# A change to a kernel

A Trainium2 kernel in raw Bass. Each change is traced through the code before it is run; then its result is given, and at the end why.

## The inputs

From the reference program:

~~~python
D_MODEL = 1024
BATCH = 1
SEQ = 256
DEPTH = 2
CHUNK = 64
N_MEM = 256
N_BRANCH = 5
BRANCH_WIDTH = D_MODEL // 2
N_HEADS = 4
HEAD_DIM = BRANCH_WIDTH // N_HEADS
SB_BLOCK = 128
GMLP_BLOCK = 128
GM_GROUPS = 4
CONV_WIDTH = 4
ROPE_BASE = 10000.0
EPS = 1e-6
_first_inputs = first_inputs
_narrow_inputs = first_inputs
XA_HEADS = 4
XA_HD = D_MODEL // XA_HEADS
W_A = D_MODEL
H_A = 8
HD_A = W_A // H_A
CONV_A = 4
C_RG = 8.0
W_B = D_MODEL // 2
POOL_WINDOWS = (2, 4, 8, 16)
G_B = len(POOL_WINDOWS)
HD_B = W_B // G_B
IN_AB = 2 * W_A + W_B
OUT_AB = W_A + W_B
CONV_C = 31
D_FF = 3 * D_MODEL
CONV_F = 3
N_EVEN = (DEPTH + 1) // 2
N_ODD = DEPTH // 2
_drawn_inputs = setup_inputs
def setup_inputs(seed=0):
    out = dict(first_inputs(seed))
    for name, value in second_inputs(seed + 1).items():
        if name != "x":
            out[name + "_2"] = value
    return out
def setup_inputs(seed=0):
    import zlib
    import numpy as np
    out = dict(_drawn_inputs(seed))
    spreads = {}
    factors = {'ab_norm_2': 6.898,
     'a_conv_b_2': 4.79,
     'a_gate_x_b_2': 8.0,
     'a_gate_a_b_2': 8.0,
     'b_group_b_2': 8.0,
     'c_norm_2': 25.709,
     'c_b_pw1_2': 47.451,
     'c_dw_b_2': 36.162,
     'c_ln_g_2': 33.012,
     'c_ln_b_2': 64.0,
     'c_b_pw2_2': 52.904,
     'xa_norm_2': 8.0,
     'xa_mem_norm_2': 8.0,
     'f_norm_2': 4.029,
     'f_dw_b_2': 8.0,
     'final_norm_2': 7.738}
    for name, (base, spread) in spreads.items():
        noise = np.random.default_rng([zlib.crc32(name.encode()), seed]).standard_normal(out[name].shape)
        drawn = base * np.exp(spread * noise) if base else spread * noise
        out[name] = jnp.asarray(drawn.astype(out[name].dtype))
    for name, factor in factors.items():
        out[name] = (out[name] * factor).astype(out[name].dtype)
    return out
~~~

## The kernel

This version passes the check below. Parts that the changes do not touch are left out, as marked.

~~~python
import concourse.bass as bass
import numpy as np
from concourse import mybir
from contextlib import ExitStack
F32 = mybir.dt.float32
F32R = mybir.dt.float32r
I32 = mybir.dt.int32
ACT = mybir.ActivationFunctionType
ALU = mybir.AluOpType
AX = mybir.AxisListType
P = 128
S, D = 256, 1024
NT, KD = S // P, D // P
DEPTH = 2
W = D // 2
H, HD = 4, P
EPS = 1e-6
BIG = 1e30
RAW = 8
SPLIT = 8
BANKS = 8
FF = 3 * D
KF = FF // P
TRI = 3 * P
SBQ, SBK, SBV, SBZ = (i * W for i in range(4))
MLQ, MLK, MLV, MLO, MLZ = (4 * W + i * W for i in range(5))
MLI = 9 * W
MLF = MLI + H
GMU, GMV, GMZ = (MLF + H + i * W for i in range(3))
RTQ, RTK, RTV, RTZ = (GMZ + W + i * W for i in range(4))
XAQ, XAZ = RTZ + W, RTZ + 2 * W
GATE = XAZ + W
C_ID, C_TRI, C_LKM, C_NB, C_MLN, C_GMM = 0, 128, 256, 640, 1024, 1152
C_DEC, C_INV, C_ONE = 1280, 2304, 2368
C_ALL = 2496
# ... lines 36 to 40 left out
    for at, inner, valid, other in ((C_LKM, -1.0, 0.0, -1.0), (C_NB, 0.0, -BIG, 0.0)):
# ... lines 42 to 48 left out
        at = C_DEC + 2 * P * h
# ... lines 50 to 54 left out
def windows():
    t = np.arange(1, S + 1)
    return np.tile(np.concatenate([1.0 / np.minimum(t, 2 ** (g + 1)) for g in range(4)]).astype(np.float32), (P, 1))
class Count:
    def __init__(self, known, now):
        self.known, self.marks, self.n, self.now = known, {}, 0, now
        self.split = 0
        self.unit = 0
    @property
    def stage(self):
        return self.now[0]
    def enter(self, stage):
        self.now[0] = stage
    def __call__(self, *names):
        self.n += 1
        for name in names:
            assert (self.stage, name) not in self.marks, name
            self.marks[self.stage, name] = self.n
            self.marks["split", self.stage, name] = self.split
            self.marks["unit", self.stage, name] = self.unit
        return 1
    def at(self, name, stage=None):
        return self.known[stage or self.stage, name] if self.known else 1
    def split_at(self, name, stage=None):
        return self.known["split", stage or self.stage, name] if self.known else 0
    def unit_at(self, name, stage=None):
        return self.known["unit", stage or self.stage, name] if self.known else 0
    def has(self, name, stage):
        return self.known is not None and (stage, name) in self.known
def build(nc, A, out, known):
    kn = known or [None] * 4
    now = [None]
    PC, SC, VC, GC = (Count(kn[i], now) for i in range(4))
    ctx = ExitStack()
    with ctx:
        def sb(name, shape, dt=F32):
            return ctx.enter_context(nc.sbuf_tensor(name, shape, dt))
        def sem(name):
            return ctx.enter_context(nc.semaphore(name))
        xs = sb("x_tokens", [P, NT, D])
        h_hi = sb("h_hi", [P, KD, S], F32R)
        h_lo = sb("h_lo", [P, KD, S], F32R)
        memT = sb("mem_features", [P, KD, S])
        with nc.sbuf_tensor("weights_lo", [P, RAW, 1024], F32R) as low_of_raw:
            w_lo = low_of_raw
        raw = sb("weights_raw", [P, RAW, 1024])
        w_hi = sb("weights_hi", [P, SPLIT, 1024], F32R)
        with nc.sbuf_tensor("arena_parts", [P, 24, 1024], F32R) as parts_of_arena:
            arr = parts_of_arena
        arena = sb("arena", [P, 24, 1024])
        with nc.sbuf_tensor("constants_parts", [P, C_ALL], F32R) as parts_of_constants:
            mask_r = parts_of_constants[:, C_MLN:C_MLN + P]
        cst = sb("constants_sb", [P, C_ALL])
        wsT = sb("spatial_weights", [P, 4, P])
        with nc.sbuf_tensor("ident_parts", [P, P], F32R) as over_rows:
            ident_r = over_rows
        rows = sb("vector_rows", [P, P])
        rows2 = sb("vector_rows_2", [P, 6 * P])
        cols = sb("vector_columns", [P, 104])
        cols2 = sb("vector_columns_2", [P, 616])
        brow = sb("row_vectors", [P, 2048])
        trig = sb("cos_sin", [P, 2, NT, 64])
        pos_i = sb("positions_int", [P, NT], I32)
        pos_f = sb("positions_float", [P, NT])
        bif = sb("gate_biases", [32 + H, DEPTH])
        gr = arena[0:H, 23, :].rearrange("p (r s) -> p r s", s=S)
        gr_hl = arr[0:H, 22, 0:2 * S].rearrange("p (r s) -> p r s", s=S)
        st = sb("statistics", [P, 16, 8])
        bst = sb("bn_statistics", [P, 8])
        lam = sb("lambda_columns", [P, 4, 8])
        epsc = sb("eps_column", [P, 1])
        ps = [ctx.enter_context(nc.psum_tensor(f"bank{i}", [P, 512], F32)) for i in range(BANKS)]
        pe_done, act_done, vec_done, pool_done = (sem(n) for n in ("pe_done", "act_done", "vec_done", "pool_done"))
        raw_full = [sem(f"raw{i}_full") for i in range(RAW)]
        hi_done, lo_done = sem("hi_done"), sem("lo_done")
        ident_in, const_in, x0_in, x1_in, mem_in = (sem(n) for n in ("ident_in", "const_in", "x0_in", "x1_in", "mem_in"))
        gain_in, pos_in, bif_in, rows_in, rows2_in, mem2_in = (sem(n) for n in ("gain_in", "pos_in", "bif_in", "rows_in", "rows2_in", "mem2_in"))
        brow_in, win_in, out_done = (sem(n) for n in ("brow_in", "win_in", "out_done"))
        def sec(i, n=1):
            return arena[:, i:i + n, :].rearrange("p a n -> p (a n)")
        def tok(i):
            return arena[:, i, :].rearrange("p (t n) -> p t n", t=NT)
        def tok4(i):
            return arena[:, i, :].rearrange("p (t h n) -> p t h n", t=NT, h=H)
        def feat(i, n=1):
            return sec(i, n).rearrange("p (j s) -> p j s", s=S)
        def featr(i, n=1):
            return arr[:, i:i + n, :].rearrange("p a (j s) -> p (a j) s", s=S)
        def rows_of(i, n=2):
            return sec(i, n).rearrange("p (t n) -> p t n", t=NT)
        def con(at, n=P):
            return cst[:, at:at + n]
        def values_one(t):
            return arena[:, (8, 21)[t], 0:H * (HD + 1)].rearrange("p (h n) -> p h n", h=H)
        def summed(b):
            return b[:, 0:2 * (HD + 1)].rearrange("p (h n) -> p h n", h=2)
        ident, ones = con(C_ID), con(C_ONE)
        junk = wsT[:, :, :].rearrange("p g q -> p (g q)")
        H_HL = (h_hi, h_lo)
        M_HL = {"L0": (featr(17, 2), featr(19, 2)), "L1": (featr(13, 2), featr(15, 2)),
                "X": (featr(4, 2), featr(6, 2))}
        Y_HL = [(featr(18), featr(23)), (featr(0), featr(1))]
        YB_HL = (featr(13), featr(14))
        F_HL = [(featr(8), featr(10)), (featr(9), featr(11))]
        def two(*names):
            return [(n, i) for n in names for i in range(2)]
        def four(*names):
            return [(n, i) for n in names for i in range(4)]
        def pick(name, *at):
            return [(name, i) for i in at]
        CONV_PE = (5, 7, 6)
        SHARED, KEPT = 7, 19
        CONV_DVE, CONV_POOL = ((0, 1), (2, 4)), 3
        DIAG = {5: (18, 20), 6: (8, 10), 7: (14, 22)}
        def diag(ft, d):
            return sec(DIAG[ft][d // 16], 2)[:, d % 16 * P:(d % 16 + 1) * P]
        GATES = lambda b: two(f"yT{b}") + four(f"gate{b}", f"up{b}")
        ORDER = {}
# ... lines 173 to 189 left out
        HELD = {"sbw": "sbs"}
        PLACE, BEFORE = {}, {}
# ... lines 192 to 212 left out
        def pieces(prev):
            return [(n, t) for t in range(NT) for n in range(2)] if prev[0] == "L" else [(n, t) for n in range(2) for t in range(NT)]
        def bank(C, name, i=0):
            return ps[PLACE[C.stage, name, i]]
        def halves(b):
            return b[:, :].rearrange("p (j s) -> p j s", j=2)
        def quarters(b):
            return b[:, :].rearrange("p (h n) -> p h n", h=4)
        def weight_order():
            got = []
            def kmaj(name, lead):
                ap = A[name]
                for i in lead:
                    ap = ap[i]
                return ap.rearrange("(k p) n -> p k n", p=P)
            def col(name, lead, c, us=(0, 1, 2, 3)):
                ap = kmaj(name, lead)
                got.extend((True, ap[:, 2 * u:2 * u + 2, c:c + W]) for u in us)
            def quarter(name, lead, c):
                ap = kmaj(name, lead)
                got.extend((True, ap[:, 4 * u:4 * u + 4, c:c + S]) for u in range(2))
            def crossed(name, lead):
                for us in ((0, 1), (2, 3)):
                    for n in range(2):
                        col(name, lead, n * W, us)
            def plain(ap):
                got.append((False, ap))
            def win(l, *at):
                for c in at:
                    col("w_in", (l,), c)
            def chunk(name, lead, j):
                for n in range(2):
                    col(name, lead, n * W, (2 * j, 2 * j + 1))
# ... lines 246 to 267 left out
            def heads(name):
                return A[name][0].rearrange("h i j -> i h j")
# ... lines 270 to 305 left out
        UNITS = weight_order()
        SPLITS = [n for n, (s, _) in enumerate(UNITS) if s]
        NTH = {n: q for q, n in enumerate(SPLITS)}
        def width(n):
            src = UNITS[n][1]
            return src.shape[1] * src.shape[2]
        def spread(half):
            return half.rearrange("p (k c m) -> p k c m", k=KD, c=2)[:, :, :, 0:H]
        def gate_columns(n):
            return raw[:, n % RAW, 0:KD * 2 * H].rearrange("p (k c m) -> p k c m", k=KD, c=2)
        def splitter(C, emit):
            def up_to(n):
                while C.split < min(n, len(SPLITS)):
                    emit(C.split, SPLITS[C.split])
                    C.split += 1
            def for_tile(name, i, stage=None):
                n, u = PC.split_at((name, i), stage), PC.unit_at((name, i), stage)
                while 0 < n < len(SPLITS) and SPLITS[n] < u + RAW - 2 and (n < SPLIT or SPLITS[n - SPLIT] < u - 1):
                    n += 1
                up_to(n)
            def past(name, i, more, stage=None):
                if known:
                    up_to(PC.split_at((name, i), stage) + more)
# ... lines 329 to 331 left out
        def _(sp):
            for t, s in enumerate((x0_in, x1_in)):
                sp.dma_start(xs[:, t, :], A["x"][0][t * P:(t + 1) * P, :]).then_inc(s, 16)
            sp.dma_start(cst[:, 0:P], A["constants"][:, 0:P]).then_inc(ident_in, 16)
            for n, (split, src) in enumerate(UNITS):
                r = n % RAW
                if n == RAW:
                    sp.dma_start(cst[:, P:C_ALL], A["constants"][:, P:C_ALL]).then_inc(const_in, 16)
                if n >= RAW:
                    sp.wait_ge(pe_done, PC.at(n - RAW, "unit"))
                k, m = src.shape[1], src.shape[2]
                dst = raw[:, r, 0:k * m].rearrange("p (k m) -> p k m", k=k)
                if m < 64:
                    with nc.allow_non_contiguous_dma(reason="eight gate columns"):
                        sp.dma_start(dst, src).then_inc(raw_full[r], 16)
                else:
                    sp.dma_start(dst, src).then_inc(raw_full[r], 16)
            sp.wait_ge(vec_done, VC.at("final0", "end"))
            sp.dma_start(out[0][0:P, :], rows_of(0)[:, 0, :]).then_inc(out_done, 16)
            sp.wait_ge(act_done, SC.at("half", "end"))
            sp.dma_start(out[0][P:S, 0:W], rows_of(0)[:, 1, 0:W]).then_inc(out_done, 16)
            sp.wait_ge(vec_done, VC.at("final1", "end"))
            sp.dma_start(out[0][P:S, W:D], rows_of(0)[:, 1, W:D]).then_inc(out_done, 16)
            sp.wait_ge(out_done, 48)
        @block.gpsimd
        def _(pool):
            GC.enter("L0")
            nc.gpsimd.memset(epsc[:, :], EPS).then_inc(pool_done, GC("eps"))
            r128 = "(r c) -> r c"
            gain_rows = A["norm_pre"][0].rearrange(r128, c=P)
            pool.dma_start(rows2[0:8, 0:P], gain_rows).then_inc(gain_in, 16)
            for l in range(DEPTH):
                for src, r0, n in ((A["norm_pre"][l].rearrange(r128, c=P), 0, 8),
                                   (A["mem_norm"][l].rearrange(r128, c=P), 8, 8),
                                   (A["conv_q"][l].rearrange("k (r c) -> (k r) c", c=P), 16, 16),
                                   (A["conv_k"][l].rearrange("k (r c) -> (k r) c", c=P), 32, 16),
                                   (A["gm_bs"][l], 48, 4)):
                    pool.dma_start(rows[52 * l + r0:52 * l + r0 + n, :], src).then_inc(rows_in, 16)
            for n, name in enumerate(("b_igate", "b_fgate")):
                for l in range(DEPTH):
                    with nc.allow_non_contiguous_dma(reason="one bias per partition"):
                        pool.dma_start(bif[32 * n:32 * n + H, l:l + 1], A[name][l].rearrange("(h a) -> h a", a=1)).then_inc(bif_in, 16)
            pool.dma_start(arena[:, 6:8, :], A["mem"][0].rearrange("(t p) d -> p t d", p=P)).then_inc(mem_in, 16)
            with nc.allow_non_contiguous_dma(reason="one position per partition"):
                pool.dma_start(pos_i[:, :], A["positions"][0].rearrange("(t p) -> p t", p=P)).then_inc(pos_in, 16)
            def layer_rows(l):
                for name, o, n in (("norm_post", 0, D), ("gm_ln_g", D, W), ("gm_ln_b", D + W, W)):
                    pool.dma_start(brow[:, o:o + n], A[name][l].rearrange("(a n) -> a n", a=1).to_broadcast([P, n]))\
                        .then_inc(brow_in, 16)
            layer_rows(0)
            R = lambda t: rows2[:, t * P:(t + 1) * P]
            todo = []
            def put(t, r, ap):
                todo.append((R(t)[r:r + ap.shape[0], :], ap))
# ... lines 386 to 401 left out
            for l in range(DEPTH):
# ... lines 403 to 408 left out
                assert at == 120
            pool.wait_ge(pe_done, PC.at(("cols", 0), "L0"))
            for dst, src in todo:
                pool.dma_start(dst, src).then_inc(rows2_in, 16)
            assert len(todo) * 16 == ROWS2
            for l in range(DEPTH):
                GC.enter(f"L{l}")
                if l:
                    pool.wait_ge(pe_done, PC.at(("up4", 3), "L0"))
                    pool.dma_start(arena[:, 17:19, :], A["mem_2"][0].rearrange("(t p) d -> p t d", p=P)).then_inc(mem2_in, 16)
                    pool.wait_ge(vec_done, VC.at("res", "L0"))
                    layer_rows(1)
                pool.wait_ge(act_done, SC.at("mlz"))
                nc.gpsimd.tensor_tensor(sec(10), sec(10), sec(9), ALU.mult).then_inc(pool_done, GC("mloz"))
            pool.wait_ge(pe_done, PC.at(("up4", 3), "L1"))
            pool.dma_start(sec(17), A["windows"]).then_inc(win_in, 16)
            pool.wait_ge(vec_done, VC.at("res", "L1"))
            pool.dma_start(brow[:, 0:D], A["c_b_pw2_2"].to_broadcast([P, D])).then_inc(brow_in, 16)
            def diagonals(ft, ds):
                for d in ds:
                    c = COL_C + 48 + 8 * (30 - d) + ft
                    ins = nc.gpsimd.tensor_scalar(diag(ft, d), ident, cols2[:, c:c + 1], 1.0, ALU.mult, ALU.mult)
                ins.then_inc(pool_done, GC(f"diag{ft}{ds[0]}"))
            pool.dma_start(brow[:, D:2 * D], A["final_norm_2"].rearrange("(a d) -> a d", a=1).to_broadcast([P, D]))\
                .then_inc(brow_in, 16)
# ... lines 434 to 438 left out
            diagonals(6, range(31))
            pool.wait_ge(pe_done, PC.at(("hT", 3)))
            diagonals(7, range(16, KEPT))
            ft = CONV_POOL
# ... lines 443 to 445 left out
            for d in range(1, 31):
                c = COL_C + 48 + 8 * (30 - d) + ft
                nc.gpsimd.tensor_scalar(tap[:, d:S], feat(2, 2)[:, ft, 0:S - d], cols2[:, c:c + 1], 1.0, ALU.mult, ALU.mult)\
                    .then_inc(pool_done, GC())
                pool.wait_ge(pool_done, GC.n)
                nc.gpsimd.tensor_tensor(yp[:, d:S], yp[:, d:S], tap[:, d:S], ALU.add)\
                    .then_inc(pool_done, GC(*([f"dw{ft}"] if d == 30 else [])))
                pool.wait_ge(pool_done, GC.n)
            pool.wait_ge(brow_in, 8 * 16)
            pool.wait_ge(vec_done, VC.at("xn1"))
            for t in range(NT):
                nc.gpsimd.tensor_tensor(xs[:, t, :], xs[:, t, :], brow[:, 0:D], ALU.add).then_inc(pool_done, GC(f"bias{t}"))
        @block.scalar
        def _(act):
            def link(ins, *names):
                ins.then_inc(act_done, SC(*names))
                act.wait_ge(act_done, SC.n)
            def emit(q, n):
                act.wait_ge(raw_full[n % RAW], 16 * (n // RAW + 1))
                if q >= SPLIT:
                    act.wait_ge(pe_done, PC.at(SPLITS[q - SPLIT], "unit"))
                w = width(n)
                if w < W:
                    nc.scalar.activation(spread(w_hi[:, q % SPLIT, 0:W]), gate_columns(n), ACT.Copy).then_inc(hi_done, 1)
                    return
                nc.scalar.activation(w_hi[:, q % SPLIT, 0:w], raw[:, n % RAW, 0:w], ACT.Copy).then_inc(hi_done, 1)
            up_to, for_tile, past = splitter(SC, emit)
            def filled(name, i=0, more=None):
                if more is None:
                    for_tile(name, i)
                else:
                    past(name, i, more)
                act.wait_ge(pe_done, PC.at((name, i)))
                return bank(SC, name, i)
            def after_vec(name, stage=None):
                up_to(VC.split_at(name, stage))
                return VC.at(name, stage)
            def copy(dst, name, i, func=ACT.Copy, *marks, view=None, **kw):
                b = filled(name, i)
                link(nc.scalar.activation(dst, (view(b) if view else b[:, :]), func, **kw), ("free", name, i), *marks)
            def claim(name, i):
                stage, *tile = BEFORE[SC.stage, name, i]
                key = ("free", *tile)
                if VC.has(key, stage):
                    act.wait_ge(vec_done, VC.at(key, stage))
                return bank(SC, name, i)
            def part(dst, name, i, *marks):
                link(nc.scalar.activation(dst, halves(filled(name, i)), ACT.Copy), *marks)
            def log_exp_table():
                act.preload_act_table_set("natural_log_exp_and_others")
            def square(src, name, t, n):
                link(nc.scalar.activation(junk, src, ACT.Square, accum_out=st[:, 8, 2 * t + n:2 * t + n + 1]), f"{name}.ss{n}{t}")
            def root(name, t, stage=None):
                act.wait_ge(vec_done, after_vec(f"{'next' if stage else name}.base{t}", stage))
                link(nc.scalar.activation(st[:, 1, t:t + 1], st[:, 8, 2 * t + 1:2 * t + 2], ACT.Ln, scale=1.0 / D,
                                          bias=st[:, 9, t:t + 1]))
                link(nc.scalar.activation(st[:, 1, t:t + 1], st[:, 1, t:t + 1], ACT.Exp, scale=-0.5), f"{name}.rstd{t}")
            def whole_norm(src, name):
                log_exp_table()
                for t in range(NT):
                    for n in range(2):
                        square(src[:, t, n * 512:(n + 1) * 512], name, t, n)
                for t in range(NT):
                    root(name, t)
            def next_norm(prev):
                log_exp_table()
                for n, t in pieces(prev):
                    if (n, t) == (1, 1):
                        past("o", 3, 2, prev)
                    act.wait_ge(vec_done, after_vec(f"res{n}{t}", prev))
                    square(xs[:, t, n * 512:(n + 1) * 512], "h", t, n)
                    if n:
                        root("h", t, prev)
            def gains(col, c):
                for i in range(4):
                    b = halves(filled("hT", i, 2))
                    for j in range(2):
                        k = 2 * i + j
                        link(nc.scalar.activation(h_hi[:, k, :], b[:, j, :], ACT.Copy, scale=c[:, col + k:col + k + 1]),
                             *(["hT%d" % i] if j else []))
            def mem_gains(dst, col, c):
                for k in range(KD):
                    link(nc.scalar.activation(dst[0][:, k, :], memT[:, k, :], ACT.Copy, scale=c[:, col + k:col + k + 1]),
                         f"n_hi{k}")
            def rms(name, n):
                act.wait_ge(vec_done, after_vec(name + ".ms"))
                link(nc.scalar.activation(st[:, 1, 0:n], st[:, 0, 0:n], ACT.Ln))
                link(nc.scalar.activation(st[:, 1, 0:n], st[:, 1, 0:n], ACT.Exp, scale=-0.5), name + ".rstd")
            def layer(l):
                SC.enter(f"L{l}")
                if l == 0:
                    act.wait_ge(pool_done, GC.at("eps"))
                    log_exp_table()
                    for t, s in enumerate((x0_in, x1_in)):
                        act.wait_ge(s, 16)
                        for n in range(2):
                            square(xs[:, t, n * 512:(n + 1) * 512], "h", t, n)
                    for t in range(NT):
                        root("h", t)
                    copy(cols[:, 0:8], "cols", 0, ACT.Copy, "gain", view=lambda b: b[:, 0:8])
                    up_to(2)
                else:
                    next_norm("L0")
                gains(52 * l, cols)
                if l == 0:
                    copy(cols[:, 8:104], "cols", 1, ACT.Copy, "cols", view=lambda b: b[:, 8:104])
                if l:
                    for i in range(2):
                        copy(feat(4)[:, 2 * i:2 * i + 2, :], "mk", i, ACT.Copy, f"mk{i}", view=halves)
                for i in range(2):
                    copy(feat(0)[:, 2 * i:2 * i + 2, :], "sbq", i, ACT.Copy, f"sbq{i}", view=halves, scale=HD ** -0.5)
                for i in range(2):
                    copy(feat(1)[:, 2 * i:2 * i + 2, :], "sbk", i, ACT.Copy, f"sbk{i}", view=halves)
                log_exp_table()
                act.wait_ge(vec_done, after_vec("mlf"))
                link(nc.scalar.activation(gr[:, 1, :], gr[:, 0, :], ACT.Abs))
                link(nc.scalar.activation(gr[:, 1, :], gr[:, 1, :], ACT.Exp, scale=-1.0))
                link(nc.scalar.activation(gr[:, 1, :], gr[:, 1, :], ACT.Ln, bias=1.0), "mlf.ln")
                if l == 0:
                    act.wait_ge(mem_in, 16)
                    whole_norm(rows_of(6), "mem")
                else:
                    act.wait_ge(mem2_in, 16)
                    whole_norm(rows_of(17), "mem")
                for t in range(NT):
                    copy(tok(2)[:, t, :], "sbv", t, ACT.Copy, f"sbv{t}")
# ... lines 572 to 602 left out
                def taps(n, name, s):
                    for i in range(2):
                        b = halves(filled(name, i))
                        for j in range(2):
                            ft = 2 * i + j
                            c = 52 * l + 16 + 16 * n + 12 + ft
                            link(nc.scalar.activation(feat(s)[:, ft, :], b[:, j, :], ACT.Copy, scale=cols[:, c:c + 1]),
                                 f"{name}.tap{ft}")
# ... lines 611 to 651 left out
                def head_norm(name):
                    log_exp_table()
                    act.wait_ge(vec_done, after_vec(name + ".cen"))
                    act.wait_ge(pool_done, GC.at("mloz"))
                    link(nc.scalar.activation(sec(9), sec(22), ACT.Square), name + ".sq")
                    rms(name, 8)
# ... lines 658 to 686 left out
                def gates(b):
# ... lines 688 to 692 left out
                    elif b == 0:
                        act.wait_ge(pool_done, GC.at("mloz"))
                    else:
                        act.wait_ge(vec_done, after_vec("gmy"))
# ... lines 697 to 772 left out
                def soft(h):
                    act.wait_ge(vec_done, after_vec(f"max{h}"))
                    b = filled("s", h)
                    for t in range(NT):
                        link(nc.scalar.activation(pr[:, h * 512 + t * S:h * 512 + (t + 1) * S], b[:, t * S:(t + 1) * S], ACT.Exp,
                                                  scale=1.0 / 16, bias=st[:, 4, 2 * h + t:2 * h + t + 1],
                                                  accum_out=st[:, 5, 2 * h + t:2 * h + t + 1]),
                             *([("free", "s", h), f"e{h}"] if t else []))
# ... lines 781 to 806 left out
                def high(j):
                    act.wait_ge(vec_done, after_vec(f"h{j}"))
                    link(nc.scalar.activation(F_HL[j % 2][0], feat(j % 2), ACT.Copy), f"h{j}hi")
# ... lines 810 to 878 left out
        def _(dve):
            def link(ins, *names):
                ins.then_inc(vec_done, VC(*names))
                dve.wait_ge(vec_done, VC.n)
            tt, ts, stt = nc.vector.tensor_tensor, nc.vector.tensor_scalar, nc.vector.scalar_tensor_tensor
            def emit(q, n):
                dve.wait_ge(hi_done, q + 1)
                w = width(n)
                if w < W:
                    tt(spread(w_lo[:, n % RAW, W:2 * W]), gate_columns(n), spread(w_hi[:, q % SPLIT, 0:W]).bitcast(F32), ALU.subtract)\
                        .then_inc(lo_done, 1)
                    return
                tt(w_lo[:, n % RAW, 0:w], raw[:, n % RAW, 0:w], w_hi[:, q % SPLIT, 0:w].bitcast(F32), ALU.subtract)\
                    .then_inc(lo_done, 1)
            up_to, for_tile, past = splitter(VC, emit)
            def filled(name, i=0, more=None):
                if more is None:
                    for_tile(name, i)
                else:
                    past(name, i, more)
                dve.wait_ge(pe_done, PC.at((name, i)))
                return bank(VC, name, i)
            def after_act(name, stage=None):
                up_to(SC.split_at(name, stage))
                return SC.at(name, stage)
            def base(name, t, stage=None):
                dve.wait_ge(act_done, after_act(f"{name}.ss0{t}", stage))
                link(ts(st[:, 9, t:t + 1], st[:, 8, 2 * t:2 * t + 1], 1.0 / D, EPS, ALU.mult, ALU.add), f"{'next' if stage else name}.base{t}")
            def normalise(src, dst, name, mark):
                for t in range(NT):
                    dve.wait_ge(act_done, after_act(f"{name}.rstd{t}"))
                    link(ts(dst[:, t, :], src[:, t, :], st[:, 1, t:t + 1], None, ALU.mult), f"{mark}{t}")
            def whole_norm(src, dst, name, mark, based=False):
                if not based:
                    for t in range(NT):
                        base(name, t)
                normalise(src, dst, name, mark)
            def low_part(col, c):
                for i in range(4):
                    b = halves(filled("hT", i, 2))
                    dve.wait_ge(act_done, after_act("hT%d" % i))
                    for j in range(2):
                        k = 2 * i + j
                        link(stt(h_lo[:, k, :], b[:, j, :], c[:, col + k:col + k + 1], h_hi[:, k, :].bitcast(F32),
                                 ALU.mult, ALU.subtract), *([("free", "hT", i), "h_lo%d" % i] if j else []))
            def mem_low(dst, col, c):
                for k in range(KD):
                    dve.wait_ge(act_done, after_act(f"n_hi{k}"))
                    link(stt(dst[1][:, k, :], memT[:, k, :], c[:, col + k:col + k + 1], dst[0][:, k, :].bitcast(F32),
                             ALU.mult, ALU.subtract), *([f"n_lo{k // 2}"] if k % 2 else []))
            def low_of_bank(name, i, hi, lo, waits, *marks):
                b = halves(filled(name, i))
                dve.wait_ge(act_done, after_act(waits))
                link(tt(lo, b, hi.bitcast(F32), ALU.subtract), ("free", name, i), *marks)
            xn = rows_of(22)
            cosv, sinv = (trig[:, a].unsqueeze(2).to_broadcast([P, NT, H, 64]) for a in range(2))
            def angles():
                dve.wait_ge(pos_in, 16)
                dve.wait_ge(const_in, 16)
                link(nc.vector.tensor_copy(pos_f[:, :], pos_i[:, :]))
                ang, n, r = (arena[:, 5, a * 128:(a + 1) * 128].rearrange("p (t n) -> p t n", t=2) for a in range(3))
                cs = arena[:, 4, 0:256].rearrange("p (a t n) -> p a t n", a=2, t=2)
                for t in range(NT):
                    link(ts(ang[:, t, :], con(C_INV, 64), pos_f[:, t:t + 1], None, ALU.mult))
                MAGIC = 1.5 * 2.0 ** 23
# ... lines 944 to 952 left out
                PI = 3.1415925
# ... lines 954 to 956 left out
                link(ts(n, r, float(np.pi), float(-2 * np.pi), ALU.is_gt, ALU.mult))
                link(tt(r, r, n, ALU.add))
                link(ts(cs[:, 0], r, PI, -PI, ALU.min, ALU.max), "trig.in")
            def residual(then):
                for n, t in pieces("X"):
                    if n and not t:
                        for i in range(NT):
                            base("h", i, then)
                        if then == "end":
                            link(tt(rows_of(0)[:, 1, 0:W], xs[:, 1, 0:W], brow[:, D:D + W], ALU.mult), "gained")
                    b = filled("o", 2 * n + t, 2 if n else None)
                    xv = xs[:, t, n * 512:(n + 1) * 512]
                    link(tt(xv, b[:, :], xv, ALU.add), ("free", "o", 2 * n + t), f"res{n}{t}")
            def layer(l):
                VC.enter(f"L{l}")
                whole_norm(xs, xn, "h", "xn", based=l > 0)
                low_part(52 * l, cols)
                b = filled("mlif")
                dve.wait_ge(bif_in, 4 * 16)
                link(ts(gr[:, 0, :], b[32:32 + H, 0:S], bif[32:32 + H, l:l + 1], None, ALU.add), "mlf")
                link(ts(gr[:, 2, :], b[0:H, 0:S], bif[0:H, l:l + 1], None, ALU.add), ("free", "mlif", 0))
                dve.wait_ge(act_done, after_act("mlf.ln"))
                link(stt(gr[:, 0, :], gr[:, 0, :], 0.0, gr[:, 1, :], ALU.min, ALU.subtract))
                link(ts(gr[:, 1, :], gr[:, 0, :], 0.0, 1.0, ALU.mult, ALU.add))
                link(nc.vector.tensor_tensor_scan(gr[:, 3, :], gr[:, 1, :], gr[:, 0, :], 0.0, ALU.mult, ALU.add))
                link(tt(gr[:, 2, :], gr[:, 2, :], gr[:, 3, :], ALU.subtract))
                link(nc.vector.tensor_tensor_scan(gr[:, 1, :], gr[:, 2, :], gr[:, 2, :], 0.0, ALU.max, ALU.max))
                link(ts(gr[:, 0, :], gr[:, 1, :], -1.0, None, ALU.mult))
                link(tt(gr[:, 3, :], gr[:, 0, :], gr[:, 3, :], ALU.subtract), "mlrows")
                link(nc.vector.tensor_copy(gr_hl[:, 0, :], gr[:, 0, :]))
                if l == 0:
                    dve.wait_ge(const_in, 16)
                    link(nc.vector.tensor_copy(ident_r[:, :], ident))
                    link(nc.vector.tensor_copy(mask_r, con(C_MLN)))
                link(tt(gr_hl[:, 1, :], gr[:, 0, :], gr_hl[:, 0, :].bitcast(F32), ALU.subtract), "mlstab")
                m = rows_of(17 if l else 6)
                whole_norm(m, m, "mem", "mem.n")
                if l == 0:
                    angles()
# ... lines 996 to 1047 left out
                def rotary(name, s, d):
                    dve.wait_ge(act_done, after_act(name + "1"))
                    x1, x2 = tok4(s)[:, :, :, 0:64], tok4(s)[:, :, :, 64:128]
                    y1, y2 = tok4(d)[:, :, :, 0:64], tok4(d)[:, :, :, 64:128]
                    t1, t2 = tok4(22)[:, :, :, 0:64], tok4(22)[:, :, :, 64:128]
                    for t in range(NT):
                        link(tt(t1[:, t], x2[:, t], sinv[:, t], ALU.mult))
                        link(tt(y1[:, t], x1[:, t], cosv[:, t], ALU.mult))
                        link(tt(y1[:, t], y1[:, t], t1[:, t], ALU.subtract))
                        link(tt(t2[:, t], x2[:, t], cosv[:, t], ALU.mult))
                        link(tt(y2[:, t], x1[:, t], sinv[:, t], ALU.mult))
                        link(tt(y2[:, t], y2[:, t], t2[:, t], ALU.add), *([name + "r"] if t else []))
                dve.wait_ge(act_done, after_act("trig", "L0"))
                rotary("rtq", 0, 17)
                rotary("rtk", 1, 18)
# ... lines 1063 to 1065 left out
                def head_norm(name, gate):
                    hb = sec(22).rearrange("p (g n) -> p g n", g=8)
                    link(nc.vector.tensor_reduce(st[:, 6, :], hb, AX.X, ALU.add))
                    link(ts(st[:, 6, :], st[:, 6, :], 1.0 / HD, None, ALU.mult))
                    link(tt(hb, hb, st[:, 6, :].unsqueeze(2).to_broadcast([P, 8, HD]), ALU.subtract), name + ".cen")
                    dve.wait_ge(act_done, after_act(name + ".sq"))
                    link(nc.vector.tensor_reduce(st[:, 6, :], sec(9).rearrange("p (g n) -> p g n", g=8), AX.X, ALU.add))
                    link(ts(st[:, 0, :], st[:, 6, :], 1.0 / HD, EPS, ALU.mult, ALU.add), name + ".ms")
                    dve.wait_ge(act_done, after_act(name + ".rstd"))
                    link(tt(hb, hb, st[:, 1, :].unsqueeze(2).to_broadcast([P, 8, HD]), ALU.mult))
                    link(tt(sec(gate), sec(gate), sec(22), ALU.mult), name + ".y")
                for i in range(4):
                    b = summed(filled("mly", i))[:, :, 0:HD]
                    t, h = i // 2, i % 2 * 2
                    link(tt(tok4(22)[:, t, h:h + 2], b, st[:, 2, 2 * i:2 * i + 2].unsqueeze(2).to_broadcast([P, 2, HD]), ALU.mult),
                         ("free", "mly", i))
                dve.wait_ge(pool_done, GC.at("mloz"))
                head_norm("ml", 10)
                for t in range(NT):
# ... lines 1085 to 1089 left out
                for h in range(H):
# ... lines 1091 to 1094 left out
                    link(tt(e[:, S:TRI], b[:, S:TRI], dec[:, 0:P], ALU.mult), f"rtsc{h}", ("free", "rts", h))
                dve.wait_ge(act_done, after_act("gm.rstd"))
                for t in range(NT):
                    link(ts(tok(20)[:, t, :], tok(20)[:, t, :], st[:, 7, 2 * t:2 * t + 1], st[:, 1, t:t + 1], ALU.subtract, ALU.mult))
# ... lines 1099 to 1125 left out
                def y_low(b):
                    hi, lo = Y_HL[b % 2]
                    for i in range(2):
                        low_of_bank(f"yT{b}", i, hi[:, 2 * i:2 * i + 2, :], lo[:, 2 * i:2 * i + 2, :], f"yT{b}hi{i}", f"yT{b}lo{i}")
                def mg_low(*at):
                    for i in at:
                        low_of_bank("mgT", i, h_hi[:, 2 * i:2 * i + 2, :], h_lo[:, 2 * i:2 * i + 2, :], f"mgT{i}", f"mg_lo{i}")
# ... lines 1133 to 1178 left out
                for t in range(NT):
                    dve.wait_ge(act_done, after_act(f"post.rstd{t}"))
                    for n in range(2):
                        if t and n:
# ... lines 1183 to 1248 left out
                def top(h):
                    b = halves(filled("s", h))
                    link(nc.vector.tensor_reduce(st[:, 4, 2 * h:2 * h + 2], b, AX.X, ALU.max))
                    link(ts(st[:, 4, 2 * h:2 * h + 2], st[:, 4, 2 * h:2 * h + 2], -1.0 / 16, None, ALU.mult), f"max{h}")
                def divide(h):
                    dve.wait_ge(act_done, after_act(f"e{h}"))
                    link(nc.vector.reciprocal(st[:, 5, 2 * h:2 * h + 2], st[:, 5, 2 * h:2 * h + 2]))
                    for t in range(NT):
                        v = pr[:, h * 512 + t * S:h * 512 + (t + 1) * S]
                        link(ts(v, v, st[:, 5, 2 * h + t:2 * h + t + 1], None, ALU.mult), *([f"pn{h}"] if t else []))
# ... lines 1259 to 1298 left out
            def glu(i):
                b = halves(filled("ca", i))
                dve.wait_ge(act_done, after_act(f"cb{i}"))
                for j in range(2):
                    ft = 2 * i + j
                    link(stt(feat(2, 2)[:, ft, :], b[:, j, :], cols2[:, COL_C + 8 + ft:COL_C + 9 + ft], feat(0, 2)[:, ft, :],
                             ALU.add, ALU.mult), f"glu{ft}", *([("free", "ca", i)] if j else []))
# ... lines 1306 to 1320 left out
            def first_taps(d):
                past("ca", 0, 4 + d // 4 + (d > 13))
                if d in (13, 24):
                    glu(1 if d == 13 else 2)
            def shared_tap(d):
                if d == KEPT:
                    dve.wait_ge(pe_done, PC.at(("cv", SHARED)))
                c = w0 + 8 * (30 - d) + SHARED
                b = bank(VC, "cv", SHARED)
                stt(b[:, d:S], feat(2, 2)[:, SHARED, 0:S - d], cols2[:, c:c + 1], b[:, d:S], ALU.mult, ALU.add)\
                    .then_inc(vec_done, VC(*([f"cv{SHARED}"] if d == 30 else [])))
                dve.wait_ge(vec_done, VC.n - 1)
            def more_taps(d):
                if d == 4:
                    glu(3)
                if d > 4:
                    past("ca", 3, min(d // 4, SPLIT))
                if d >= KEPT:
                    shared_tap(d)
# ... lines 1340 to 1346 left out
            dve.wait_ge(act_done, after_act(f"cv{SHARED}"))
            dve.wait_ge(pool_done, GC.at(f"dw{CONV_POOL}"))
            for u in range(4):
                at = slice(2 * u, 2 * u + 2)
                link(tt(feat(8, 2)[:, at, :], y[:, at, :], bc, ALU.subtract), f"cen{u}")
            b = filled("var", 0)
            link(ts(row, b[:, 0:S], 1.0 / D, EPS, ALU.mult, ALU.add), ("free", "var", 0), "var")
            dve.wait_ge(act_done, after_act("rstd"))
            for u in range(4):
                at = slice(2 * u, 2 * u + 2)
                link(tt(feat(8, 2)[:, at, :], feat(8, 2)[:, at, :], bc, ALU.mult), f"xhat{u}")
            for u in range(4):
# ... lines 1359 to 1361 left out
                link(tt(h_lo[:, at, :], feat(10, 2)[:, at, :], h_hi[:, at, :].bitcast(F32), ALU.subtract), f"c_lo{u}")
            dve.wait_ge(pool_done, GC.at("bias1"))
            residual("X1")
            cross(1)
# ... lines 1366 to 1372 left out
        def _(pe):
            mm = nc.tensor.matmul
            at = [0]
            ALL = (0, 1, 2, 3)
            def begin(name, i=0):
                before = BEFORE[PC.stage, name, i]
                if before is not None:
                    stage, *tile = before
                    key = ("free", *tile)
                    if SC.has(key, stage):
                        pe.wait_ge(act_done, SC.at(key, stage))
                    elif VC.has(key, stage):
                        pe.wait_ge(vec_done, VC.at(key, stage))
                    else:
                        assert known is None, before
                return bank(PC, name, i)
            def end(ins, name, i=0):
                ins.then_inc(pe_done, PC((name, i)))
# ... lines 1391 to 1403 left out
            def gate_unit():
                n = at[0]
                unit(KD, 2 * H)
                return [x.rearrange("p (k m) -> p k m", k=KD) for x in (w_hi[:, NTH[n] % SPLIT, 0:W], w_lo[:, n % RAW, W:2 * W])]
            def used(ins, *names):
                ins.then_inc(pe_done, PC(*names))
                PC.marks["unit", at[0] - 1] = PC.n
            def passes(w, src):
                return (w[0], src[0]), (w[1], src[0]), (w[0], src[1])
# ... lines 1413 to 1443 left out
            def turn(name, i, src):
                b = halves(begin(name, i))
                for j in range(2):
                    for t in range(NT):
                        ins = nc.tensor.transpose(b[:, j, t * P:(t + 1) * P], src[:, t, (2 * i + j) * P:(2 * i + j + 1) * P], ident)
                end(ins, name, i)
            def norm_T():
                bs = [halves(begin("hT", i)) for i in range(4)]
                for t in range(NT):
                    pe.wait_ge(vec_done, VC.at(f"xn{t}"))
                    for i in range(4):
                        for j in range(2):
                            k = 2 * i + j
                            ins = nc.tensor.transpose(bs[i][:, j, t * P:(t + 1) * P], rows_of(22)[:, t, k * P:(k + 1) * P], ident)
                        if t:
                            end(ins, "hT", i)
            def scores(name, h, q, k):
                b = begin(name, h)
                mm(b[:, 0:S], k[:, h, 0:P], q[:, h, :], start=True, stop=True)
                end(mm(b[:, S:TRI], k[:, h, P:S], q[:, h, P:S], start=False, stop=True, skip_group_check=True), name, h)
            def mix(name, t, w, v):
                b = begin(name, t)
                for h in range(H):
                    o = h * TRI
                    y = b[:, h * HD:(h + 1) * HD]
                    if t == 0:
                        ins = mm(y, w[:, o:o + P], v[:, 0, h * HD:(h + 1) * HD], start=True, stop=True)
                    else:
                        mm(y, w[:, o + P:o + S], v[:, 0, h * HD:(h + 1) * HD], start=True, stop=False)
                        ins = mm(y, w[:, o + S:o + TRI], v[:, 1, h * HD:(h + 1) * HD], start=False, stop=True)
                end(ins, name, t)
            def layer(l):
                PC.enter(f"L{l}")
                if l == 0:
                    pe.wait_ge(ident_in, 16)
                    pe.wait_ge(gain_in, 16)
                    b = begin("cols")
                    end(nc.tensor.transpose(b[:, 0:8], rows2[0:8, 0:P], ident[0:8, 0:8]), "cols")
                else:
                    pe.wait_ge(vec_done, VC.at("n_lo3", "L0"))
                    proj_F("mk", src=M_HL["L1"], us=(0, 1, 2), last=False)
                norm_T()
                if l == 0:
                    pe.wait_ge(rows_in, 10 * 16)
                    b = begin("cols", 1)
                    end(nc.tensor.transpose(b[:, 0:104], rows[0:104, :], ident[0:104, 0:104]), "cols", 1)
                else:
                    proj_F("mk", src=M_HL["L1"], us=(3,), first=False)
                proj_F("sbq", ready="h_lo%d")
                proj_F("sbk")
                w = gate_unit()
                b = begin("mlif")
                for k in range(KD):
                    for n, (wp, sp_) in enumerate(passes(w, H_HL)):
                        ins = mm(b[0:32 + H, 0:S], wp[:, k, 0:32 + H], sp_[:, k, :],
                                 start=k == 0 and n == 0, stop=k == KD - 1 and n == 2)
                used(ins, ("mlif", 0))
# ... lines 1501 to 1608 left out
                YS = [3, 10, 21, 7, 17]
# ... lines 1610 to 1702 left out
                def logits(h):
                    b = halves(begin("s", h))
                    for t in range(NT):
                        for d in range(2):
                            ins = mm(b[:, t, :], q[:, 2 * h + d, t * P:(t + 1) * P], k[:, 2 * h + d, :], start=d == 0, stop=d == 1)
                    end(ins, "s", h)
                def p_T(h):
                    pe.wait_ge(vec_done, VC.at(f"pn{h}"))
                    b = halves(begin("p", h))
                    for m in range(2):
                        for t in range(NT):
                            o = h * 512 + t * S + m * P
                            ins = nc.tensor.transpose(b[:, m, t * P:(t + 1) * P], sec(2, 2)[:, o:o + P], ident)
                    end(ins, "p", h)
                def values(h):
                    pe.wait_ge(act_done, SC.at(f"pT{h}"))
                    b = halves(begin("oT", h))
                    for d in range(2):
                        for m in range(2):
                            c = h * 256 + d * P
                            ins = mm(b[:, d, :], v[:, m, c:c + P], sec(8, 2)[:, h * 512 + m * S:h * 512 + (m + 1) * S],
                                     start=m == 0, stop=m == 1)
                    end(ins, "oT", h)
# ... lines 1726 to 1755 left out
                def down(j):
                    for n in range(2):
                        proj_T("o", 2 * n, src=F_HL[j % 2], us=(0, 1), first=j == 0, last=j == 5, ready=f"h{j}lo")
# ... lines 1759 to 1784 left out
            def mu(*tiles):
                for k in tiles:
# ... lines 1787 to 1790 left out
                    elif k == CONV_POOL:
                        pe.wait_ge(pool_done, GC.at(f"dw{k}"))
                    else:
                        pe.wait_ge(vec_done, VC.at(f"dw{k}"))
# ... lines 1795 to 1800 left out
            for ft in CONV_PE:
                taps = KEPT if ft == SHARED else 31
                pe.wait_ge(pool_done, GC.at("diag716" if ft == SHARED else f"diag{ft}0"))
                pe.wait_ge(vec_done, VC.at(f"glu{ft}"))
                b = begin("cv", ft)
# ... lines 1806 to 1825 left out
COL_AB, COL_C, COL_F = 0, 80, (376, 496)
ROWS2 = 25 * 16
_INS = ["x", "mem", "positions", "norm_pre", "norm_post", "w_in", "b_igate", "b_fgate", "conv_q", "conv_k", "gm_ln_g",
# ... lines 1829 to 1833 left out
def kernel(**inputs):
# ... lines 1835 to 1841 left out
    known, before = None, ()
    while known != before:
        before = known
        nc = _bacc.Bacc("TRN2", target_bir_lowering=False, num_devices=1, dynamic_dma_scratch_size=4096)
        A = {n: nc.dram_tensor(f"in_{n}_dram", arrays[f"in_{n}_dram"].shape,
                               _mybir.dt.from_np(arrays[f"in_{n}_dram"].dtype), kind="ExternalInput").ap()
             for n in _INS + ["constants", "windows"]}
        out = nc.dram_tensor("out_0_dram", (1, S, D), F32, kind="ExternalOutput").ap()
# ... lines 1850 to 1853 left out
~~~

## The check

Each version is built for the chip and then run in the instruction-level simulator with its race detector on. The run must end, and the outputs must be finite and agree with the reference within bounds. A version can fail by a data race, a semaphore race, a deadlock, NaN or inf, wrong values, a read of memory that it has not written, or a refusal by the build. The simulator fills memory that was never written with NaN and refuses most reads of bytes that still belong to an earlier tile.

## Change 1, to the kernel above

~~~diff
--- before.py
+++ after.py
@@ -122,7 +122,7 @@
         st = sb("statistics", [P, 16, 8])
         bst = sb("bn_statistics", [P, 8])
         lam = sb("lambda_columns", [P, 4, 8])
-        epsc = sb("eps_column", [P, 1])
+        epsc = sb("eps_column", [P, 1])[:, :]
         ps = [ctx.enter_context(nc.psum_tensor(f"bank{i}", [P, 512], F32)) for i in range(BANKS)]
         pe_done, act_done, vec_done, pool_done = (sem(n) for n in ("pe_done", "act_done", "vec_done", "pool_done"))
         raw_full = [sem(f"raw{i}_full") for i in range(RAW)]
@@ -356,7 +356,7 @@
         @block.gpsimd
         def _(pool):
             GC.enter("L0")
-            nc.gpsimd.memset(epsc[:, :], EPS).then_inc(pool_done, GC("eps"))
+            nc.gpsimd.memset(epsc, EPS).then_inc(pool_done, GC("eps"))
             r128 = "(r c) -> r c"
             gain_rows = A["norm_pre"][0].rearrange(r128, c=P)
             pool.dma_start(rows2[0:8, 0:P], gain_rows).then_inc(gain_in, 16)
@@ -518,7 +518,7 @@
                         root("h", t, prev)
             def gains(col, c):
                 for i in range(4):
-                    b = halves(filled("hT", i, 2))
+                    b = halves(filled("hT", i, (1, 1, 2, 3)[i] if now[0] == "L0" else 2))
                     for j in range(2):
                         k = 2 * i + j
                         link(nc.scalar.activation(h_hi[:, k, :], b[:, j, :], ACT.Copy, scale=c[:, col + k:col + k + 1]),
@@ -538,12 +538,11 @@
                     log_exp_table()
                     for t, s in enumerate((x0_in, x1_in)):
                         act.wait_ge(s, 16)
-                        for n in range(2):
-                            square(xs[:, t, n * 512:(n + 1) * 512], "h", t, n)
-                    for t in range(NT):
-                        root("h", t)
+                        link(nc.scalar.activation(sec(21), xs[:, t, :], ACT.Square, accum_out=st[:, 8, t:t + 1]))
+                        link(nc.scalar.activation(st[:, 1, t:t + 1], st[:, 8, t:t + 1], ACT.Ln, scale=1.0 / D, bias=epsc))
+                        link(nc.scalar.activation(st[:, 1, t:t + 1], st[:, 1, t:t + 1], ACT.Exp, scale=-0.5), f"h.rstd{t}")
                     copy(cols[:, 0:8], "cols", 0, ACT.Copy, "gain", view=lambda b: b[:, 0:8])
-                    up_to(2)
+                    up_to(1)
                 else:
                     next_norm("L0")
                 gains(52 * l, cols)
@@ -915,7 +914,7 @@
                 normalise(src, dst, name, mark)
             def low_part(col, c):
                 for i in range(4):
-                    b = halves(filled("hT", i, 2))
+                    b = halves(filled("hT", i, (1, 1, 2, 3)[i] if now[0] == "L0" else 2))
                     dve.wait_ge(act_done, after_act("hT%d" % i))
                     for j in range(2):
                         k = 2 * i + j
@@ -969,7 +968,9 @@
                     link(tt(xv, b[:, :], xv, ALU.add), ("free", "o", 2 * n + t), f"res{n}{t}")
             def layer(l):
                 VC.enter(f"L{l}")
-                whole_norm(xs, xn, "h", "xn", based=l > 0)
+                if l == 0:
+                    link(nc.vector.memset(sec(23)[:, 0:S], 0.0), "warm")
+                whole_norm(xs, xn, "h", "xn", based=True)
                 low_part(52 * l, cols)
                 b = filled("mlif")
                 dve.wait_ge(bif_in, 4 * 16)
@@ -1475,6 +1476,10 @@
             def layer(l):
                 PC.enter(f"L{l}")
                 if l == 0:
+                    pe.wait_ge(vec_done, VC.at("warm"))
+                    idle = sec(23)[:, 0:S]
+                    for n in range(10):
+                        mm(ps[7][:, 0:S], idle[:, 0:P], idle, start=True, stop=True)
                     pe.wait_ge(ident_in, 16)
                     pe.wait_ge(gain_in, 16)
                     b = begin("cols")
~~~

### Trace

1. The diff, hunk by hunk.
 - `epsc` becomes the full view `[P, 1]` of `eps_column`.
 - The Pool memset takes `epsc` and still increments `pool_done` under "eps".
 - `gains` in stage L0 passes 1, 1, 2, 3 to `filled` instead of 2 (weight splits on ScalarE).
 - ScalarE's first layer replaces four half-row `square` calls and `root` with one Square per token tile into `sec(21)`, then Ln with `bias=epsc`, then Exp. It touches `st[:, 8, 0:2]`, `st[:, 1, 0:2]` and `act_done`. `up_to(2)` becomes `up_to(1)`.
 - `low_part` on VectorE gets the same split counts.
 - VectorE's `layer(0)` begins with a memset of `sec(23)[:, 0:S]`, marked "warm", and calls `whole_norm` with `based=True`, so `base("h", t)` no longer runs there.
 - PE waits for "warm" and issues ten matmuls from `sec(23)[:, 0:S]` into `ps[7]`, with no increment.

2. The `epsc` view. The only printed uses are the memset, legal on GpSimd in SBUF, and the new `bias=epsc`. ScalarE reads it after `act.wait_ge(pool_done, GC.at("eps"))`, which stands unchanged above the loop. "eps" is the first mark of GC in L0 and therefore value 1. The bytes are written under that name before the read, and a `[128,1]` pointer bias is an ordinary ACTIVATE operand.

3. Split counts. `past` calls `up_to(PC.split_at(("hT", i)) + more)`. In L0 no weight unit precedes `norm_T` in the printed PE code, so the base is 0.
 - ScalarE: `up_to(1)` emits split 0. Then i=0 and i=1 ask for 1, i=2 asks for 2 (emits split 1), i=3 asks for 3 (emits split 2). Each waits only `raw_full[n % RAW]` at 16, since q < 8 avoids the PE wait.
 - VectorE: i=0 asks for 1 and waits `hi_done` >= 1, issued by ScalarE before `gains`. At i=2 it asks for 2 and waits `hi_done` >= 2, which ScalarE emits after "hT1" with no wait on VectorE. At i=3 the count is 3 on both sides.
 - Could `now[0]` hold a wrong stage? `SC.enter` and `VC.enter` set it at the head of each `layer(l)`, before these calls. No cycle arises; later `for_tile` calls raise the count as needed.

4. The new statistics on ScalarE. For t=0: wait `x0_in` 16; Square reads `xs[:, 0, :]`, writes `sec(21)` (1024 floats, matching 1024 inputs) and the sum to `st[:, 8, 0:1]`; Ln reads that sum, scaled by 1/1024, plus eps, and writes `st[:, 1, 0:1]`; Exp rewrites it and marks "h.rstd0". For t=1 the same runs on column 1 after `x1_in`. Every one is inside `link`, which waits for its own completion, so the accumulator and Ln results are complete before being read. The value is exp(-0.5 ln(mean square + eps)), the required reciprocal root.
 Does `sec(21)` belong to anyone this early? The printed loads at this time go to blocks 6 and 7; block 21 is used later by `values_one(1)`, whose writer is left out. The two Squares complete before "h.rstd1", on which VectorE, and through it PE, later waits.

5. Waits removed with `base` and `root`. VectorE used to wait for "h.ss0{t}" in L0, and ScalarE for "h.base{t}". The new chain needs neither, because the eps term comes from `epsc`. `normalise` keeps `dve.wait_ge(act_done, after_act(f"h.rstd{t}"))`. In layer 1, `next_norm` still calls `square` and `root`, so the "h.ss" and "h.rstd" marks exist there. The mem norm keeps `based=False`. Nothing is left looking up a missing mark in the printed lines.

6. PE's new start. "warm" is the first VC increment, so `pe.wait_ge(vec_done, 1)` is met once the memset is complete. All 128 partitions of columns 0 to 255 are then zero; stationary [128,128] and moving [128,256] are read from written bytes. The output is 256 fp32 columns, 1 KiB, within one 2 KiB bank. No increment is attached, so `PC` counts are unaffected.
 Does `ps[7]` collide with a later use? The next matmul tile there is written by PE in its own queue, and the Trainium skill's tensor-engine page states that MATMULs start and complete in program order. A reader of that bank awaits a later `pe_done`. This side is ordered.

7. The other side: who next writes the bytes that the ten matmuls read? `xn = rows_of(22)` is `sec(22, 2)` viewed as "p (t n)" with t=2 and n=1024. Tile t=0 is arena block 22; t=1 is arena block 23, columns 0 to 1023. `sec(23)[:, 0:S]` is therefore exactly the first 256 columns of `xn[:, 1, :]`, on all partitions.
 In `normalise`, VectorE's second trip issues `ts(dst[:, 1, :], src[:, 1, :], st[:, 1, 1:2], None, ALU.mult)`, writing block 23. What orders that write after the ten PE reads?
 - The memset's `link` waits `vec_done` 1, its own completion. It starts PE but says nothing of PE finishing.
 - Trip t=0 waits "h.rstd0", then writes block 22.
 - Trip t=1 waits "h.rstd1". `after_act` calls `up_to(SC.split_at(...))`, which is 0 there, so nothing more is waited on.

8. Could "h.rstd1" carry a PE dependence indirectly? ScalarE before it waits only `pool_done` "eps", `x0_in`, `x1_in` and its own `act_done`. The `copy` of "cols", the first ScalarE wait on `pe_done`, comes after both rstd marks. The SP loads of `xs` are issued first with no wait. Pool's "eps" memset precedes its first `pe_done` wait. The matmuls themselves increment nothing; the first PE increment, on the "cols" transpose, is not awaited by VectorE before trip t=1. So no chain leads from the ten reads to the write.
 The Trainium skill's overview says the engines run in parallel, ordered only through semaphores, and that unsynchronised access to the same memory is a hazard. PE reading block 23 and VectorE writing it are such a pair. Likely timing, with the matmuls short beside the x load and statistics, would give correct numbers since `ps[7]` is discarded, but time is not an order.

9. Remaining place: `gr`, also in block 23, is written after `filled("mlif")` waits `pe_done`; PE program order puts that past the warm matmuls. The `norm_T` reads of block 23 follow `VC.at("xn1")`. Only the "xn1" write is exposed.

10. Weighing. The statistics, split counts and bank 7 close on printed lines. The fault is the write-after-read on `sec(23)[:, 0:256]`: ten PE matmuls against VectorE's `xn1` write, with no semaphore path on any schedule. Values would probably stay right, so the race detector is what should meet it first. The forecast is a data race; the doubt left is whether the detector judges by order or by observed overlap.

Verdict before the run: it fails with a data race (chance of passing: 12 in 100).

### Result

The version failed with a data race.

~~~text
RaceCondition: Single-core race (core 0)
WRITE(arena) without proper synchronization with prior op READ(arena) which is PE instruction #10, but this WRITE is only synchronized with PE instructions through #0.
Prior Instruction I-8911 :  PE Matmult out=[dt.float32@bank7_set:[[512, 128], [1, 256]]] in=[dt.float32@arena_set+23552:[[24576, 128], [1, 256]], dt.float32@arena_set+23552:[[24576, 128], [1, 128]]] start_tensor_calc=True stop_tensor_calc=True tile_size=(128, 128) tile_position=(0, 0) 
Current Instruction I-5093 : DVE TensorScalarPtr wait:S[act_done]>=6 out=[dt.float32@arena_set+23552:[[24576, 128], [1, 1024]]] in=[dt.float32@x_tokens_set+1024:[[2048, 128], [1, 1024]], dt.float32@statistics_set+9:[[128, 128], [1, 1]]] op0=AluOpType.mult reverse0=False op1=AluOpType.bypass reverse1=False apply_transpose=False is_tensor_scalar_addr=False is_scalar_tensor_tensor=False is_tensor_tensor_scan=False negate_second_output=False  update:S[vec_done]++1
~~~

## Trying a fix

Step 7 found it. The message's `arena_set+23552` is 23 × 1024, the block of `xn[:, 1, :]`; PE #10 is a warm matmul, and `act_done>=6` is "h.rstd1". The last warm matmul must signal, and VectorE must wait before `whole_norm`.

~~~diff
--- before.py
+++ after.py
@@ -971,4 +971,5 @@
                 if l == 0:
                     link(nc.vector.memset(sec(23)[:, 0:S], 0.0), "warm")
+                    dve.wait_ge(pe_done, PC.at(("warm", 0)))
                 whole_norm(xs, xn, "h", "xn", based=True)
                 low_part(52 * l, cols)
@@ -1480,5 +1481,6 @@
                     idle = sec(23)[:, 0:S]
                     for n in range(10):
-                        mm(ps[7][:, 0:S], idle[:, 0:P], idle, start=True, stop=True)
+                        ins = mm(ps[7][:, 0:S], idle[:, 0:P], idle, start=True, stop=True)
+                    end(ins, "warm")
                     pe.wait_ge(ident_in, 16)
                     pe.wait_ge(gain_in, 16)
~~~

The increment on the tenth matmul follows all ten reads, so the wait orders the "xn1" write after them. PE itself waits only for "warm" before that increment, so no cycle arises. Every later PE count rises by one, which the repeated build recomputes through `known`. The remaining doubt is a second fault hidden by the first, likely at a left-out use of block 21. A pass is expected. Chance of passing: 86 in 100.

The patched version passed the check.

The pass confirms that the added wait cures the race and that the shifted PE counts resolve; the patched version was not run on a chip. "VectorE must wait before `whole_norm`" asks too much: only the t=1 trip writes block 23. The t=0 write to block 22 now also waits, so its possible overlap with the matmuls is lost. By the printed order a wait between the two trips of `normalise`, in this call alone, would do; that was not run. The forecast's doubt about block 21 was a guess at left-out lines.

## Why change 1 failed

The deciding rule, which the Trainium skill's overview page states, is that engines run in parallel and only semaphores order them. Before the change the printed PE code first read block 23 in `norm_T`, after `VC.at("xn1")`, so layer 0's first write there had no earlier PE read to wait for.

On a chip the order would equally be missing, but only the idle matmuls could read changed bytes. Their product in `ps[7]` has no printed reader, and printed matmul groups begin with `start=True`. By the printed code only the checker objects; bank 7's next user is left out, and a chip was not run.

The trace in hindsight. Steps 7 and 8 decided it and hold. Step 4 rested on left-out lines for other users of `sec(21)`, and step 6 for the next tile in `ps[7]`; the patched version still uses both and passed, so the check accepts them with the added increment and wait. Step 10's doubt, whether the detector judges by order or by overlap, is answered by the message's "without proper synchronization". Its guess that values would stay right was not tested on its own.

To carry over. When added instructions read a borrowed buffer, find the next writer of any of those bytes on another engine, through every view of the buffer, and check that its waits lead, directly or through other engines, to an increment made at or after the end of those reads.
